# A change to a kernel

A Trainium2 kernel in raw Bass. Each change is traced through the code before it is run; then its result is given, and at the end why.

## The inputs

From the reference program:

~~~python
D_MODEL = 1024
BATCH = 1
SEQ = 256
DEPTH = 1
HEAD_DIM = 64
N_HEADS = 4
BRANCH_W = N_HEADS * HEAD_DIM
N_BRANCH = 4
Q_BLOCK = 128
CMP_BLOCK = 32
SEL_BLOCK = 64
SEL_TOPK = 16
NSA_WINDOW = 512
SWA_WINDOW = 128
SWA_KV_HEADS = 2
RET_CHUNK = 128
RMS_EPS = 1e-6
LN_EPS = 1e-5
NEG_INF = -1e30
TINY = 1e-30
FORCED_SCORE = 1e4
IN_WIDTHS = (
    BRANCH_W, 6 * HEAD_DIM, 3 * N_HEADS, BRANCH_W,
    BRANCH_W, SWA_KV_HEADS * HEAD_DIM, SWA_KV_HEADS * HEAD_DIM, BRANCH_W,
    BRANCH_W, BRANCH_W, BRANCH_W, BRANCH_W,
    BRANCH_W, BRANCH_W, BRANCH_W, BRANCH_W,
)
IN_W = sum(IN_WIDTHS)
IN_OFFSETS = tuple(int(v) for v in np.cumsum(IN_WIDTHS)[:-1])
DEPTH_2 = 2
N_A_LAYERS = DEPTH_2 // 2
N_B_LAYERS = DEPTH_2 - N_A_LAYERS
CONV_WIDTH = 31
DIFF_HEADS = 8
DIFF_HEAD_DIM = 64
DIFF_V_DIM = 2 * DIFF_HEAD_DIM
ROT_DIM = DIFF_HEAD_DIM // 4
ROPE_THETA = 500000.0
MEM_TOKENS = 256
MEM_HEADS = 4
MEM_HEAD_DIM = D_MODEL // MEM_HEADS
SUBLN_EPS = 1e-5
def setup_inputs(seed=0):
    out = dict(first_inputs(seed))
    for name, value in second_inputs(seed + 1).items():
        if name != "x":
            out[name + "_2"] = value
    return out
def setup_inputs(seed=0):
    import zlib
    import numpy as np
    out = dict(_drawn_inputs(seed))
    spreads = {}
    factors = {'b_ada': 3.063,
     'norm_g': 3.098,
     'cmp_pos': 8.0,
     'sink': 8.0,
     'norm_mix_2': 3.468,
     'norm_mem_2': 8.0,
     'norm_ffn_2': 3.117,
     'norm_final_2': 2.963,
     'conv_b_pw1_2': 5.93,
     'conv_ln_g_2': 2.907,
     'conv_ln_b_2': 5.5,
     'conv_b_pw2_2': 3.209,
     'kv_norm_2': 4.857,
     'diff_lambda_k1_2': 4.685,
     'diff_lambda_k2_2': 5.248,
     'diff_subln_g_2': 6.195}
    for name, (base, spread) in spreads.items():
        noise = np.random.default_rng([zlib.crc32(name.encode()), seed]).standard_normal(out[name].shape)
        drawn = base * np.exp(spread * noise) if base else spread * noise
        out[name] = jnp.asarray(drawn.astype(out[name].dtype))
    for name, factor in factors.items():
        out[name] = (out[name] * factor).astype(out[name].dtype)
    return out
~~~

## The kernel

This version passes the check below. Parts that the changes do not touch are left out, as marked.

~~~python
from contextlib import ExitStack
import numpy as np
import concourse.bass as bass
from concourse import mybir
F32 = mybir.dt.float32
F32R = mybir.dt.float32r
I32 = mybir.dt.int32
ALU = mybir.AluOpType
ACT = mybir.ActivationFunctionType
AX = mybir.AxisListType
P = 128
D = 1024
S = 256
NT = S // P
KT = D // P
# ... lines 16 to 27 left out
CK, CN = 4, 512
# ... lines 29 to 42 left out
N_VECTOR_ROWS = sum(n for *_, n in VECTORS.values())
# ... lines 44 to 94 left out
def weight_plan(w):
# ... lines 96 to 125 left out
    values = [chunk for c in range(0, D, CN) for chunk in chunks(w["mem_w_v_2"][0], KT, [(c, CN)])]
    plan.extend(values[:2])
# ... lines 128 to 147 left out
    plan.extend(values[2:])
# ... lines 149 to 189 left out
class Ring:
    def __init__(self, name, tensors):
        self.name, self.tensors, self.at, self.keys = name, tensors, {}, []
    def take(self, key):
        if key not in self.at:
            self.at[key] = len(self.keys)
            self.keys.append(key)
# ... lines 197 to 201 left out
    def before(self, key):
        i = self.at.get(key, 0) - len(self.tensors)
        return self.free(self.keys[i]) if i >= 0 else None
class Operand:
    def __init__(self, name, parts, before=None):
        self.name, (self.high, self.low, *parts), self.before = name, parts, before
# ... lines 208 to 214 left out
class Kernel:
    N_RAW, N_SPLIT = 4, 3
# ... lines 217 to 240 left out
    def pair(self, name, tiles, n=S, at=None):
        step = 4 * tiles * n
        return tuple(self.sb(f"{name}_{part}", [P, tiles, n], F32R, None if at is None else at + i * step)[:, :, :]
                     for i, part in enumerate(("high", "low")))
# ... lines 245 to 280 left out
    def layout(self):
# ... lines 282 to 292 left out
        self.H_mem, self.H_ffn = ([ops[f"{name}{layer}"] for layer in range(2)] for name in ("mem", "ffn"))
# ... lines 294 to 330 left out
        self.norms = {
            ("mem", 0): Norm(self, "mem0", self.H_mem[0]), ("ffn", 0): Norm(self, "ffn0", self.H_ffn[0]), ("after", 0): Norm(self, "kv", self.H_kv),
            ("q", 1): Norm(self, "q", self.H_q, "kv"), ("mem", 1): Norm(self, "mem1", self.H_mem[1]), ("ffn", 1): Norm(self, "ffn1", self.H_ffn[1]),
# ... lines 334 to 404 left out
def weave(tasks, fill=(), limit=3, ahead=False):
# ... lines 406 to 418 left out
    drain(fill)
def interleave(lane, queues, fill, spread=False, ahead=False):
# ... lines 421 to 438 left out
    while more or any(tasks or active for tasks, _, active in queues):
# ... lines 440 to 444 left out
        else:
            drain(row)
# ... lines 447 to 450 left out
        drain(row)
def drain(gen):
    for _ in gen:
        pass
# ... lines 455 to 472 left out
def vec_split(k, n, gate=True):
    if n < len(k.split):
        i, j = k.split[n], n % k.N_SPLIT
        raw, (high, low) = raw_of(k, i), parts_of(k, i, j)
        k.vec.wait_ge(("weights high", i), ("weights", i), ("multiplied", n - k.N_SPLIT) if n >= k.N_SPLIT else None)
        k.vec.eng.tensor_tensor(low, raw, high.bitcast(F32), ALU.subtract).then_inc(*k.vec.tells("weights_low", ("weights low", i)))
        if gate and i + 1 < len(k.plan) and k.plan[i + 1][2][0] == "gate":
            vec_modulation(k, *k.plan[i + 1][2])
def vec_modulation(k, name, n, first):
# ... lines 482 to 484 left out
    for j in range(CK):
# ... lines 486 to 491 left out
        else:
            V.eng.scalar_tensor_tensor(total, raw[:, j, :], number, total, ALU.mult, ALU.add).then_inc(
                *V.tells("modulations", (name, n), ("weights low", i)))
# ... lines 495 to 505 left out
def pe_block(k, key, x, tiles, items, order=None, inside={}, early={}):
    pe = k.pe
    for b in range(1 + max(i[0] for i in items)):
        k.product.take((key, b))
    if order is None:
        order = [(first, items) for first in range(0, tiles, CK)]
    else:
        order = [(first, [i for i in items if i[0] in mine]) for first, mine in order]
    started = set()
    for step, (first, part) in enumerate(order):
        i = pe.chunk
        high, low = parts_of(k, k.split[i], i % k.N_SPLIT)
        pe.wait_ge(("weights low", k.split[i]), x.ready(first // CK))
        n = 0
        for b, off, t, col, w in part:
            bank = k.product.of((key, b))
            if b not in started:
                pe.wait_ge(k.product.before((key, b)))
            for j, kt in enumerate(range(first, min(first + CK, tiles))):
                for xs, ws in ((x.low, high), (x.high, low), (x.high, high)):
                    if t is None:
                        a, r, wide = ws[:, j, col:col + P], xs[:, kt, :], S
                    else:
                        a, r, wide = xs[:, kt, t * P:(t + 1) * P], ws[:, j, col:col + w], w
                    mm = pe.eng.matmul(bank[:, off:off + wide], a, r, start=b not in started, stop=True, skip_group_check=True)
                    started.add(b)
                    n += 1
                    if (step, n) in early:
                        mm.then_inc(*pe.tells("products", early[step, n]))
                    if (step, n) in inside:
                        inside[step, n]()
                if pe.between and (t is not None or j % 2):
                    next(pe.between, None)
        pe.chunk += 1
        mm.then_inc(*pe.tells("products", ("products", key, step), ("products", key), ("multiplied", i), x.taken(first // CK)))
        yield step
def tokens(w=CN):
    return [(t, 0, t, 0, w) for t in range(NT)]
FEATURES = [(i // 2, S * (i % 2), None, P * i, P) for i in range(CK)]
def pe_apart(k, key, ring, x):
# ... lines 546 to 548 left out
    for step, first in enumerate(range(0, KT, CK)):
        i = pe.chunk
        pe.chunk += 1
        high, low = parts_of(k, k.split[i], i % k.N_SPLIT)
        pe.wait_ge(("weights low", k.split[i]), x.ready(step))
        for b in range(CK):
# ... lines 555 to 557 left out
            for j in range(CK):
                pe.eng.matmul(bank[:, :].rearrange("p (i n) -> p i n", n=S), high[:, j, column], x.parts[:, :, first + j, :], start=first + j == 0,
                              stop=True, skip_group_check=True)
                mm = pe.eng.matmul(bank[:, 0:S], low[:, j, column], x.high[:, first + j, :], start=False, stop=True, skip_group_check=True)
# ... lines 562 to 566 left out
def pe_columns(k, key, x, tiles, inside={}, early={}):
    return pe_block(k, key, x, tiles, tokens(), None, inside, early)
def pe_square(k, key, x, inside={}):
    return pe_block(k, key, x, KT, [(2 * n + t, 0, t, 0, CN) for n in range(2) for t in range(NT)],
                    [(first, (2 * n, 2 * n + 1)) for first in range(0, KT, CK) for n in range(2)], inside)
# ... lines 572 to 577 left out
def turned_views(k, key, x, tile0, t, n=CK):
    at = slice(tile0, tile0 + n)
    hi, lo = (v[:, at, t * P:(t + 1) * P] for v in (x.high, x.low))
# ... lines 581 to 585 left out
def vec_turn(k, key, x, tile0, t, n=CK, scale=None):
    hi, lo, ps = turned_views(k, key, x, tile0, t, n)
    k.vec.wait_ge(x.free(tile0 // CK), ("turned", key), ("operand high", key))
    if scale is None:
        low = k.vec.eng.tensor_tensor(lo, ps, hi.bitcast(F32), ALU.subtract)
    else:
        low = k.vec.eng.scalar_tensor_tensor(lo, ps, scale, hi.bitcast(F32), ALU.mult, ALU.subtract)
    low.then_inc(*k.vec.tells("operand_low", x.ready(tile0 // CK), k.small.free(key)))
# ... lines 594 to 603 left out
        g.wait_ge(g.last)
        g.eng.tensor_scalar(root, root, scale, None, ALU.mult).then_inc(*g.tells("roots", ("root", key)))
class Norm:
    def __init__(self, k, name, x=None, of=None):
        self.k, self.name, self.x, self.of = k, name, x, of or name
    def views(self, n, t):
        at = slice(n * CN, (n + 1) * CN)
        return self.k.X[:, t, at], self.k.HN[:, t, at], self.k.gains[0][:, at]
    def act(self, n, t):
        x, A, k = self.views(n, t)[0], self.k.act, self.k
        sums = k.stat(("sums", self.name), 2 * NT)
        i = n * NT + t
        A.wait_ge(A.last, ("x", self.of, n, t))
        A.eng.activation(k.junk[:, :], x, ACT.Square, accum_out=sums[:, i:i + 1]).then_inc(*A.tells("squares", ("squares", self.name)))
    def pool_finish(self):
        g, k = self.k.pool, self.k
        sums, mean = k.stat(("sums", self.name), 2 * NT), k.stat(("mean", self.name), NT)
        g.wait_ge(g.last, ("squares", self.name))
        g.eng.tensor_tensor(mean, sums[:, 0:NT], sums[:, NT:2 * NT], ALU.add).then_inc(*g.tells("pool_steps"))
        g.wait_ge(g.last)
        g.eng.tensor_scalar(mean, mean, 1.0 / D, RMS_EPS, ALU.mult, ALU.add).then_inc(*g.tells("pool_steps"))
        g.wait_ge(g.last)
        g.eng.tensor_tensor(self.roots(), mean, k.half[:, 0:NT], ALU.pow).then_inc(*g.tells("roots", ("root", self.name)))
    def roots(self):
        return self.k.stat(("roots", self.name), NT)
    def root(self, t):
        return self.roots()[:, t:t + 1]
    def pe_turn(self, n, b):
        k, key = self.k, (self.name, n, b)
        bank = k.small.take(key)
        k.pe.wait_ge(("x", self.of, n, 0), ("x", self.of, n, 1), k.small.before(key))
        for j in range(2):
            c = (CK * n + 2 * b + j) * P
            for t in range(NT):
                tr = k.pe.eng.transpose(bank[:, j * S + t * P:j * S + (t + 1) * P], k.X[:, t, c:c + P], k.ident)
        tr.then_inc(*k.pe.tells("turned", ("turned", key)))
    def pe_behind(self, step, n, places):
        return {(step, at): lambda b=b: self.pe_turn(n, b) for b, at in enumerate(places)}
    def turned(self, n, b):
        for j in range(2):
            f = CK * n + 2 * b + j
            yield self.x.high[:, f, :], self.x.low[:, f, :], self.k.small.of((self.name, n, b))[:, j * S:(j + 1) * S], self.k.vcol[self.name][:, f:f + 1]
    def act_turn(self, n):
        A = self.k.act
        for b in range(2):
            key = (self.name, n, b)
            A.wait_ge(self.x.free(n), ("turned", key))
            for hi, _, ps, gain in self.turned(n, b):
                A.eng.activation(hi, ps, ACT.Copy, scale=gain).then_inc(*A.tells("operand_high", ("operand high", key)))
    def act_squares(self, n):
        for t in range(NT):
            self.act(n, t)
    def vec_turn(self, n):
        V = self.k.vec
        for b in range(2):
            key = (self.name, n, b)
            V.wait_ge(self.x.free(n), ("turned", key), ("operand high", key))
            for hi, lo, ps, gain in self.turned(n, b):
                V.eng.scalar_tensor_tensor(lo, ps, gain, hi.bitcast(F32), ALU.mult, ALU.subtract).then_inc(
                    *V.tells("operand_low", self.x.ready(n), self.k.small.free(key)))
WIDE_PLACES, NARROW_PLACES = (9, 13), (16, 24)
def pe_add_to_x(k, key, x, norm, inside={}):
    for _ in pe_square(k, key, x, {**inside, **norm.pe_behind(3, 0, WIDE_PLACES)}):
        yield
def act_split_memory(k, layer, what):
    of, high = (k.mem_keys, k.keys_high) if what == "keys" else (k.mem_values, k.values_high)
    k.act.wait_ge(k.act.last, (f"mem {what}", layer))
    k.act.eng.activation(high[:, :, :], of[:, :, :], ACT.Copy).then_inc(*k.act.tells("memory_high", (f"{what} high", layer)))
def vec_split_memory(k, layer, what):
    of, high, low = (k.mem_keys, k.keys_high, k.keys_low) if what == "keys" else (k.mem_values, k.values_high, k.values_low)
# ... lines 674 to 680 stand in the diff
        if layer is not None and step in SPLIT_MEMORY:
            act_split_memory(k, layer, SPLIT_MEMORY[step])
        if step == 3:
            norm.act_turn(0)
            norm.act_squares(0)
        yield
def vec_add_to_x(k, key, norm, layer=None):
    for step in range(4):
        if step == 3:
            for t in range(NT):
                vec_add(k, (key, t), ("products", key, 2), norm, 0, t)
        vec_chunk(k)
        if layer is not None and step in SPLIT_MEMORY:
            vec_split_memory(k, layer, SPLIT_MEMORY[step])
        if step == 3:
            norm.vec_turn(0)
            for t in range(NT):
                vec_add(k, (key, 2 + t), ("products", key, 3), norm, 1, t)
        yield
def vec_add(k, bank, done, norm, n, t, scale=None, *ready):
    V, x, ps = k.vec, k.X[:, t, n * CN:(n + 1) * CN], k.product.of(bank)[:, :]
    V.wait_ge(done, *ready)
    if scale is None:
        add = V.eng.tensor_tensor(x, x, ps, ALU.add)
    else:
        add = V.eng.scalar_tensor_tensor(x, ps, scale, x, ALU.mult, ALU.add)
    add.then_inc(*V.tells("x_sums", ("x", norm.name, n, t), k.product.free(bank)))
ROWS = {"norm_g": 0, "shift": KT, "scale": 2 * KT}
def pool_condition(k):
    w, g = k.w, k.pool
    for name, vector in (("norm_g", w["norm_g"][0]), ("shift", w["b_ada"][0, 0:D]), ("scale", w["b_ada"][0, D:2 * D])):
        g.eng.dma_start(k.cond_rows[ROWS[name]:ROWS[name] + KT, :], vector.rearrange("(k p) -> k p", p=P)).then_inc(*k.landed("load_rows", "condition rows"))
    g.eng.memset(k.gate[:, :], 0.0).then_inc(*g.tells("pool_steps"))
    g.wait_ge(g.last)
    g.eng.dma_start(k.gate[0:1, :], w["b_ada"][0:1, 2 * D:3 * D]).then_inc(*k.landed("load_gate_bias", "gate bias"))
    pool_inverse_root(k, "first", k.stat(("sums", "first"), NT), D, RMS_EPS, "first squares")
    at = 0
    for source, row, n in VECTORS.values():
        vector = w[source] if row is None else w[source][row]
        g.eng.dma_start(k.vector_rows[at:at + n, :], vector.rearrange("(k p) -> k p", p=P)).then_inc(*k.landed("load_vectors", "vectors"))
        at += n
    g.ended("condition")
    g.wait_ge(*k.all_ended("condition"))
def pe_first_columns(k, q):
    key, sums = ("columns", q), modulation_sums(k, "first", q)
    bank = k.small.take(key)
    k.pe.wait_ge(("first", q), "common rest" if q == QUARTERS - 1 else "common", k.small.before(key))
    for j in range(4):
        mm = k.pe.eng.matmul(bank[:, j:j + 1], sums[:, j * P:(j + 1) * P], k.ones[:, 0:1], start=j == 0, stop=True, skip_group_check=True)
    mm.then_inc(*k.pe.tells("columns", key))
def pe_scale_and_turn_x(k):
    bank = k.small.take(("x", 0))
    k.pe.wait_ge("first diagonal", k.small.before(("x", 0)))
    for j in range(2):
        for t in range(NT):
            at = j * S + t * P
            mm = k.pe.eng.matmul(bank[:, at:at + P], k.X[:, t, j * P:(j + 1) * P], k.first_diagonal[:, t, :], start=at == 0, stop=True, skip_group_check=True)
    mm.then_inc(*k.pe.tells("turned", ("x turned", 0)))
def pe_turn_x(k, q):
    bank = k.small.take(("x", q))
    k.pe.wait_ge("scaled x", k.small.before(("x", q)))
    for j in range(2):
        for t in range(NT):
            c = (2 * q + j) * P
            tr = k.pe.eng.transpose(bank[:, j * S + t * P:j * S + (t + 1) * P], k.scaled_x[:, t, c:c + P], k.ident)
    tr.then_inc(*k.pe.tells("turned", ("x turned", q)))
def pe_warm(k, n):
    k.pe.wait_ge("zeros")
    for _ in range(n):
        k.pe.eng.matmul(k.product.tensors[-1][:, 0:S], k.zeros[:, 0:P], k.zeros[:, P:P + S], start=True, stop=True, skip_group_check=True)
# ... lines 751 to 763 left out
def pe_first_block(k):
    pe, begun = k.pe, set()
    items = [("d_qk", *item) for item in FEATURES] + [("d_vz", b, 0, t, CN, CN) for b, _, t, _, _ in tokens()]
    for name, b, *_ in items:
        k.product.take((name, b))
    for q in range(QUARTERS):
# ... lines 770 to 773 left out
        for n, (name, b, off, t, col, w) in enumerate(items):
            if n == CK:
                pe.wait_ge(("weights", k.split[i], "values"))
# ... lines 777 to 836 left out
def vec_first_low(k, q):
    V, at, of = k.vec, slice(q % 2 * 2, q % 2 * 2 + 2), slice(2 * q, 2 * q + 2)
    V.wait_ge(("first high", q))
    V.eng.tensor_tensor(k.H_first.low[:, of, :], k.whole[:, at, :], k.H_first.high[:, of, :].bitcast(F32), ALU.subtract).then_inc(
# ... lines 841 to 880 left out
def act_values(k, key, vt, zt, *ready):
    A, w_v, w_z, branch = k.act, vt.shape[-1], zt.shape[-1], key[0]
    for t in range(NT):
        bank = k.product.of((key, t))
        A.wait_ge(("products", key, 1), *ready)
        A.eng.activation(vt[:, t, :], bank[:, 0:w_v], ACT.Copy).then_inc(*A.tells("values", branch + "_v"))
        A.eng.activation(zt[:, t, :], bank[:, w_v:w_v + w_z], ACT.Tanh, scale=0.5).then_inc(*A.tells("values", (branch + "_z", t)))
# ... lines 888 to 933 left out
def pe_mix_keys(k, key, slot, v, h, done, values, *events):
    bank, vh, mm = k.small.take(key), slice(h * HD, (h + 1) * HD), k.pe.eng.matmul
    k.pe.wait_ge(done, values, k.small.before(key))
# ... lines 937 to 956 left out
def turned_y_views(k, branch):
    x = k.y_op[branch]
    hi, lo = (v.rearrange("p k (t n) -> p t k n", t=NT) for v in (x.high, x.low))
# ... lines 960 to 1083 left out
    sp, sums, after = turned.of(key), k.small.take(("c sums", h)), table(k, "after")
# ... lines 1085 to 1133 left out
def pe_softmax(k, name, q, kk_of, v_of, heads, t, queries, values):
# ... lines 1135 to 1145 left out
    pe.wait_ge(("turned rows", key), values, k.small.before((key, "mixed")))
# ... lines 1147 to 1217 left out
def pe_compressed(k):
# ... lines 1219 to 1234 left out
    b0, b1 = k.small.take("cmp keys"), k.small.take("cmp values")
    pe.wait_ge("cmp hidden", "cmp hidden 4", "cmp_w2", k.small.before("cmp keys"), k.small.before("cmp values"))
    pe.eng.matmul(b0[0:HD, 0:NC], k.cmp_w2[0:HD, :], hid[0:HD, :], start=True, stop=True).then_inc(*pe.tells("compressed", "cmp keys"))
    pe.eng.matmul(b1[0:NH * NC, 0:HD], hid4[HD:P, :], k.cmp_w2[HD:P, :], start=True, stop=True).then_inc(*pe.tells("compressed", "cmp values"))
    yield
    bank = k.small.take("cmp scores")
    pe.wait_ge("cmp keys copied", k.small.before("cmp scores"))
# ... lines 1242 to 1256 left out
    pe.wait_ge("cmp turned copied", "cmp values copied", k.small.before("cmp mixed"))
# ... lines 1258 to 1278 left out
def vec_compressed(k, y):
# ... lines 1280 to 1298 left out
    V.wait_ge("cmp keys")
    V.eng.tensor_scalar(kc[0:HD, :], k.small.of("cmp keys")[0:HD, 0:NC], 0.5, None, ALU.mult).then_inc(
        *V.tells("cmp_kv", "cmp keys copied", k.small.free("cmp keys")))
    V.wait_ge("cmp values", "block")
    V.eng.scalar_tensor_tensor(vc.rearrange("p (h d) -> p h d", d=HD), k.small.of("cmp values")[0:half, 0:HD].unsqueeze(1).broadcast_to((half, NH, HD)),
                               0.5, table(k, "block")[0:half, :].rearrange("p (h d) -> p h d", d=HD), ALU.mult, ALU.mult).then_inc(
        *V.tells("cmp_kv", "cmp values copied", k.small.free("cmp values")))
# ... lines 1306 to 1404 left out
def pe_branches(k):
    told = dict.fromkeys("abcd", 0)
    def fill():
        yield from pe_first_block(k)
        yield from pe_block(k, "c_qk", k.H_first, KT, FEATURES)
        yield from pe_columns(k, "c_vz", k.H_first, KT)
        yield from pe_block(k, "b_qk", k.H_first, KT, FEATURES[:3])
        yield from pe_block(k, "b_vz", k.H_first, KT, tokens(384))
        yield from pe_block(k, "a_vz", k.H_first, KT, tokens(2 * HD + 3 * NH + BW))
        yield from pe_block(k, "a_qk", k.H_first, KT, FEATURES)
# ... lines 1415 to 1539 left out
def pe_first_output(k):
    for n in range(D // CN):
        drain(pe_merge_branch(k, ORDER[-1], n))
# ... lines 1543 to 1546 left out
    drain(pe_square(k, "w_out", k.H_merged))
# ... lines 1548 to 1569 left out
def vec_first_output(k):
    V = k.vec
    k.fills["vec"] = vec_chunks(k, 8)
    for n in range(D // CN):
        drain(vec_merge_branch(k, ORDER[-1], n))
    for n in range(2):
        next(k.fills["vec"])
        vec_turn_merged(k, n)
    squares, means, roots = k.stat("first_squares", 4 * NT), k.stat("first_means", 2 * NT), k.two_roots
    s4 = squares.rearrange("p (s n t) -> p s n t", s=2, n=2)
    m1, m2, inverse = means[:, 0:NT], means[:, NT:2 * NT], k.stat("first_inverse", NT)
    blocks = [(n, t, slice(n * CN, (n + 1) * CN)) for n in range(2) for t in range(NT)]
    def normed(n):
        for _, t, at in blocks[NT * n:NT * n + NT]:
            V.wait_ge(V.last, ("first gain", 1))
            V.eng.tensor_tensor(k.HN[:, t, at], k.X[:, t, at], k.gains[1][:, at], ALU.mult).then_inc(*V.tells("gained"))
    for _ in range(3):
        vec_chunk(k)
    for n, t, at in blocks:
        bank, x, hn = ("w_out", 2 * n + t), k.X[:, t, at], k.HN[:, t, at]
        V.wait_ge(("products", "w_out", n + 2), "layer gate")
        V.eng.tensor_tensor(hn, k.product.of(bank)[:, :], k.gate[:, at], ALU.mult).then_inc(*V.tells("vec_steps", k.product.free(bank)))
        V.wait_ge(V.last)
        V.eng.tensor_tensor(x, x, hn, ALU.add).then_inc(*V.tells("x_sums", ("first x", 0, n, t)))
        if (n, t) == (0, NT - 1):
            vec_chunk(k)
    for n, t, at in blocks:
        x = k.X[:, t, at]
        V.wait_ge(("first gain", 0), ("first squared", 0, n, t))
        V.eng.tensor_tensor(x, x, k.gains[0][:, at], ALU.mult).then_inc(*V.tells("x_sums", ("first x", 1, n, t)))
    V.wait_ge(("first squares", 0))
    V.eng.tensor_tensor(m1, s4[:, 0, 0, :], s4[:, 0, 1, :], ALU.add).then_inc(*V.tells("vec_steps"))
    V.wait_ge(V.last)
    V.eng.tensor_scalar(m1, m1, 1.0 / D, RMS_EPS, ALU.mult, ALU.add).then_inc(*V.tells("first_means", ("first mean", 0)))
    V.wait_ge(V.last)
    V.eng.reciprocal(inverse, m1).then_inc(*V.tells("vec_steps"))
    normed(0)
    V.wait_ge(("first squares", 1))
    V.eng.tensor_tensor(m2, s4[:, 1, 0, :], s4[:, 1, 1, :], ALU.add).then_inc(*V.tells("vec_steps"))
    V.wait_ge(V.last)
    V.eng.tensor_tensor(m2, m2, inverse, ALU.mult).then_inc(*V.tells("vec_steps"))
    V.wait_ge(V.last)
    V.eng.tensor_scalar(m2, m2, 1.0 / D, RMS_EPS, ALU.mult, ALU.add).then_inc(*V.tells("first_means", ("first mean", 1)))
    normed(1)
    V.wait_ge(("first root", 0), ("first root", 1))
    V.eng.tensor_tensor(roots[:, NT:2 * NT], roots[:, 0:NT], roots[:, NT:2 * NT], ALU.mult).then_inc(*V.tells("two_roots", "two roots"))
    V.ended("first")
    V.wait_ge(*k.all_ended("first"))
def pe_memory_keys(k, layer, inside=({}, {}), in_values=({}, {})):
    for n in range(D // CN):
        yield from pe_block(k, ("keys", layer, n), k.mem_op, KT, FEATURES, inside=inside[n])
    for n in range(D // CN):
        yield from pe_columns(k, ("values", layer, n), k.mem_op, KT, in_values[n])
def act_keys_out(k, layer, n):
    A, key = k.act, ("keys", layer, n)
    for b in range(2):
        A.wait_ge(A.last, ("products", key, 1))
        A.eng.activation(k.mem_keys[:, 4 * n + 2 * b:4 * n + 2 * b + 2, :], k.product.of((key, b))[:, :].rearrange("p (k n) -> p k n", n=S),
                         ACT.Copy).then_inc(*A.tells("memory_kv", ("mem keys", layer), k.product.free((key, b))))
def act_values_out(k, layer, n):
    A, key = k.act, ("values", layer, n)
    A.wait_ge(("products", key, 1))
    for t in range(NT):
        A.eng.activation(k.mem_values[:, t, n * CN:(n + 1) * CN], k.product.of((key, t))[:, :], ACT.Copy).then_inc(
            *A.tells("memory_kv", ("mem values", layer), k.product.free((key, t))))
def act_memory_keys(k, layer, inside={}):
    for out in (act_keys_out, act_values_out):
        for n in range(D // CN):
            for step in range(2):
                act_chunk(k)
                if out is act_keys_out and (n, step) in inside:
                    inside[n, step]()
                if step:
                    out(k, layer, n)
                yield
# ... lines 1645 to 1660 stand in the diff
        (1, 8): lambda: pe_memory_mix(k, layer, 2), (1, 14): lambda: pe_memory_mix(k, layer, 3)}))
    pe.ended(("memory", layer))
def pe_memory_scores(k, layer, h):
    key, pe = ("mem", layer, h), k.pe
    bank = k.small.take((key, "scores"))
    pe.wait_ge(("mem q", layer, h), ("keys split", layer), k.small.before((key, "scores")))
    for t in range(NT):
        for j in range(MHT):
            kt = h * MHT + j
            for n, (q, keys) in enumerate(((k.q_low, k.keys_high), (k.q_high, k.keys_low), (k.q_high, k.keys_high))):
                mm = pe.eng.matmul(bank[:, t * S:(t + 1) * S], q[:, kt, t * P:(t + 1) * P], keys[:, kt, :],
                                   start=t + j + n == 0, stop=True, skip_group_check=True)
    mm.then_inc(*pe.tells("scores", ("scores", key)))
def pe_memory_turn(k, layer, h):
    key, pe = ("mem", layer, h), k.pe
    bank, s = k.small.take((key, "turned")), k.rows.of(key)[:, :].rearrange("p (t n) -> p t n", t=NT)
    pe.wait_ge(("shares", key), k.small.before((key, "turned")))
    for i, (j, t) in enumerate((j, t) for j in range(2) for t in range(NT)):
        tr = pe.eng.transpose(bank[:, i * P:(i + 1) * P], s[:, t, j * P:(j + 1) * P], k.ident)
    tr.then_inc(*pe.tells("turned", ("turned", key), k.rows.free(key)))
def pe_memory_mix(k, layer, h):
    key, pe = ("mem", layer, h), k.pe
    bank, (high, low) = k.small.take((key, "mixed")), shares_parts(k, layer, h)
    pe.wait_ge(("shares split", key), ("values split", layer), k.small.before((key, "mixed")))
    for f in range(MHT):
        c = (h * MHT + f) * P
        for j in range(2):
            for n, (values, p) in enumerate(((k.values_low, high), (k.values_high, low), (k.values_high, high))):
                mm = pe.eng.matmul(bank[:, f * S:(f + 1) * S], values[:, j, c:c + P], p[:, j, :],
                                   start=f + j + n == 0, stop=True, skip_group_check=True)
    mm.then_inc(*pe.tells("mixed", ("mixed", key), k.turned.free(key)))
def memory_q_views(k, layer, h):
    at = slice(2 * h, 2 * h + 2)
    return k.q_high[:, at, :], k.q_low[:, at, :], k.product.of((("mem q", layer, h // 2), h % 2))[:, :].rearrange("p (k n) -> p k n", n=S)
def act_memory_q(k, layer, h):
    A, (high, _, ps) = k.act, memory_q_views(k, layer, h)
    A.wait_ge(("products", ("mem q", layer, h // 2), 1))
    A.eng.activation(high, ps, ACT.Copy).then_inc(*A.tells("memory_q", ("mem q high", layer, h)))
def vec_memory_q(k, layer, h):
    V, (high, low, ps) = k.vec, memory_q_views(k, layer, h)
    V.wait_ge(("mem q high", layer, h))
    V.eng.tensor_tensor(low, ps, high.bitcast(F32), ALU.subtract).then_inc(
# ... lines 1703 to 1709 stand in the diff
    A.wait_ge(A.last, ("turned", key), k.turned.before(key))
    A.eng.activation(shares_parts(k, layer, h)[0], k.small.of((key, "turned"))[:, :].rearrange("p (j n) -> p j n", n=S), ACT.Copy).then_inc(
        *A.tells("turned_rows", ("shares high", key)))
def vec_memory_turned(k, layer, h):
    V, key = k.vec, ("mem", layer, h)
    high, low = shares_parts(k, layer, h)
    V.wait_ge(("shares high", key), k.turned.before(key))
    V.eng.tensor_tensor(low, k.small.of((key, "turned"))[:, :].rearrange("p (j n) -> p j n", n=S), high.bitcast(F32), ALU.subtract).then_inc(
        *V.tells("turned_low", ("shares split", key), k.small.free((key, "turned"))))
def act_memory_exp(k, layer, h):
    A, key, scales = k.act, ("mem", layer, h), k.stat(("scales", layer), NT)
    s = k.rows.of(key)[:, :].rearrange("p (t n) -> p t n", t=NT)
    ps = k.small.of((key, "scores"))[:, :].rearrange("p (t n) -> p t n", t=NT)
    neg, sums = k.stat(("neg", key), NT), k.stat(("sums", key), NT)
    A.wait_ge(("tops", key), ("scales", layer), k.rows.before(key))
    for t in range(NT):
        A.eng.activation(s[:, t, :], ps[:, t, :], ACT.Exp, bias=neg[:, t:t + 1], scale=scales[:, t:t + 1], accum_out=sums[:, t:t + 1]).then_inc(
            *A.tells("exps", ("exp", key), k.small.free((key, "scores"))))
def act_memory(k, layer):
    A, norm = k.act, k.norms["mem", layer]
    def turned(h):
        act_memory_turned(k, layer, h)
    act_chunk(k)
# ... lines 1733 to 1754 stand in the diff
    act_attended(k, layer, 2)
    act_attended(k, layer, 3)
    drain(out)
    A.ended(("memory", layer))
    A.wait_ge(*k.all_ended(("memory", layer)))
def attended_views(k, layer, h):
    o, at = k.o_mem[layer], slice(h * MHT, (h + 1) * MHT)
    return o.high[:, at, :], o.low[:, at, :], k.small.of((("mem", layer, h), "mixed"))[:, :].rearrange("p (k n) -> p k n", n=S)
def act_attended(k, layer, h):
    hi, _, ps = attended_views(k, layer, h)
    k.act.wait_ge(("mixed", ("mem", layer, h)))
    k.act.eng.activation(hi, ps, ACT.Copy).then_inc(*k.act.tells("operand_high", ("attended high", layer, h)))
def vec_attended(k, layer, h):
    hi, lo, ps = attended_views(k, layer, h)
    k.vec.wait_ge(("mixed", ("mem", layer, h)), ("attended high", layer, h))
    k.vec.eng.tensor_tensor(lo, ps, hi.bitcast(F32), ALU.subtract).then_inc(
        *k.vec.tells("operand_low", k.o_mem[layer].ready(h // 2), k.small.free((("mem", layer, h), "mixed"))))
def vec_memory_tops(k, layer, h):
    V, key = k.vec, ("mem", layer, h)
    k.rows.take(key)
    ps = k.small.of((key, "scores"))[:, :].rearrange("p (t n) -> p t n", t=NT)
    top, neg = k.stat(("top", key), NT), k.stat(("neg", key), NT)
    V.wait_ge(("scores", key))
    V.eng.tensor_reduce(top, ps, AX.X, ALU.max).then_inc(*V.tells("vec_steps"))
    V.wait_ge(V.last, ("scales", layer))
    V.eng.tensor_tensor(neg, top, k.stat(("neg scales", layer), NT), ALU.mult).then_inc(*V.tells("tops", ("tops", key)))
def vec_memory_shares(k, layer, h):
    V, key = k.vec, ("mem", layer, h)
    s, sums, inv = k.rows.of(key)[:, :].rearrange("p (t n) -> p t n", t=NT), k.stat(("sums", key), NT), k.stat(("inv", key), NT)
    V.wait_ge(("exp", key))
    V.eng.reciprocal(inv, sums).then_inc(*V.tells("vec_steps"))
    V.wait_ge(V.last)
    V.eng.tensor_tensor(s, s, inv.unsqueeze(2).broadcast_to((P, NT, S)), ALU.mult).then_inc(*V.tells("shares", ("shares", key)))
def vec_memory(k, layer):
    V = k.vec
    norm, scale = k.norms["mem", layer], (D // MH) ** -0.5
# ... lines 1791 to 1796 stand in the diff
    V.wait_ge(V.last)
    V.eng.tensor_scalar(neg_scales, norm.roots(), -scale, None, ALU.mult).then_inc(*V.tells("scales", ("scales", layer)))
    vec_memory_q(k, layer, 0)
    vec_memory_q(k, layer, 1)
    vec_chunk(k)
    vec_memory_tops(k, layer, 0)
    vec_memory_tops(k, layer, 1)
# ... lines 1804 to 1821 stand in the diff
    vec_attended(k, layer, 2)
    vec_attended(k, layer, 3)
    drain(out)
    V.ended(("memory", layer))
    V.wait_ge(*k.all_ended(("memory", layer)))
def pool_memory(k, layer):
    k.norms["mem", layer].pool_finish()
    k.pool.ended(("memory", layer))
    k.pool.wait_ge(*k.all_ended(("memory", layer)))
FULL = FF // CN
def pe_feed(k, layer):
    pe, norm, H, hidden = k.pe, k.norms["ffn", layer], k.H_ffn[layer], k.hidden[layer]
    wide2 = FEATURES + [(b + 2, *item) for b, *item in FEATURES]
    for step in pe_block(k, ("both", layer), H, KT, wide2, [(first, banks) for first in range(0, KT, CK) for banks in ((0, 1), (2, 3))],
                         norm.pe_behind(0, 1, NARROW_PLACES)):
        if step == 1:
            key = ("ffn roots", layer)
            bank = k.small.take(key)
            pe.wait_ge(("ffn diagonal", layer), k.small.before(key))
            pe.eng.matmul(bank[:, 0:S], k.ones, k.ffn_diagonal[:, :, :].rearrange("p t n -> p (t n)"), start=True, stop=True).then_inc(
                *pe.tells("spread", key))
    for n in range(1, FULL):
        drain(pe_apart(k, ("ffn gate", layer, n), k.product, H))
        drain(pe_apart(k, ("ffn up", layer, n), k.small, H))
    drain(pe_block(k, ("ffn last", layer), H, KT, FEATURES))
    after = k.norms["after", layer]
    for n in range(D // CN):
        early = {((FT - 1) // CK, 3 * ((FT - 1) % CK + 1)): ("first tokens", layer)} if n == 1 and not after.x else {}
        for step in pe_columns(k, ("down", layer, n), hidden, FT, early=early):
            if n == 1 and step == 0 and after.x:
                for b in range(2):
                    after.pe_turn(0, b)
        if n == 0:
            pe.ended(("down", layer))
    pe.mark(("ffn end", layer))
def mid_view(slot, b):
    return slot[:, 2 * b:2 * b + 2, :]
def act_feed(k, layer, beside=None):
    A, norm, beside = k.act, k.norms["ffn", layer], iter(beside or ())
    def gates(n, banks):
        slot = k.mids.of((layer, n))
        for b in range(len(banks)):
            at = mid_view(slot, b)
            A.wait_ge(("scaled", layer, n, b))
            A.eng.activation(at, at, ACT.Silu).then_inc(*A.tells("gated", ("gated", layer, n, b)))
    def ups(n, nb):
        slot = k.mids.of((layer, n))
        for b in range(nb):
            f = CK * n + 2 * b
            A.wait_ge(("hidden", layer, f))
            A.eng.activation(k.hidden[layer].high[:, f:f + 2, :], mid_view(slot, b), ACT.Copy).then_inc(
                *A.tells("operand_high", ("hidden high", layer, f)))
    for step in range(4):
        act_chunk(k)
        if step == 0:
            norm.act_turn(1)
            norm.act_squares(1)
        if step == 2:
            gates(0, (0, 1))
        if step == 3:
            ups(0, 2)
    next(beside, None)
    for n in range(1, FULL):
        act_chunk(k)
        if n > 1:
            ups(n - 1, 2)
        act_chunk(k)
        act_chunk(k)
        gates(n, (0, 1))
        act_chunk(k)
# ... lines 1892 to 1897 left out
    after = k.norms["after", layer]
# ... lines 1899 to 1911 left out
def vec_feed(k, layer, beside=None):
# ... lines 1913 to 1920 left out
    def ups(n, done, banks):
        slot = k.mids.of((layer, n))
        for b, bank in enumerate(banks):
            f, hidden = CK * n + 2 * b, k.hidden[layer]
            at, ps = mid_view(slot, b), k.product.of(bank)[:, :].rearrange("p (k n) -> p k n", n=S)
            hi, lo = hidden.high[:, f:f + 2, :], hidden.low[:, f:f + 2, :]
# ... lines 1927 to 1946 left out
    def ups_of_last(n):
# ... lines 1948 to 1957 left out
        for b in range(2):
            f, at = CK * n + 2 * b, mid_view(slot, b)
            V.wait_ge(("hidden", layer, f), ("hidden high", layer, f))
            V.eng.tensor_tensor(hidden.low[:, f:f + 2, :], at, hidden.high[:, f:f + 2, :].bitcast(F32), ALU.subtract).then_inc(
# ... lines 1962 to 1994 left out
    after = k.norms["after", layer]
# ... lines 1996 to 2012 left out
    after = k.norms["after", layer]
# ... lines 2014 to 2057 left out
def pe_gated(k, f):
# ... lines 2059 to 2067 left out
    mm.then_inc(*pe.tells("products", ("products", key), ("weights low", i), k.H_conv.taken(0), k.H_conv.taken(1)))
# ... lines 2069 to 2083 left out
def pe_conv(k):
# ... lines 2085 to 2113 left out
    drain(fill)
    pe.ended("conv")
    drain(pe_add_to_x(k, "pw2", k.H_ln, k.norms["mem", 0]))
# ... lines 2117 to 2122 left out
def act_conv(k):
# ... lines 2124 to 2205 left out
    drain(fill)
    A.ended("conv")
    drain(act_add_to_x(k, k.norms["mem", 0], 0))
    A.wait_ge(*k.all_ended("conv"))
def vec_conv(k):
# ... lines 2211 to 2297 left out
    for h in range(2):
# ... lines 2299 to 2302 left out
        V.eng.tensor_tensor(o.low[:, at, :], y[:, at, :], o.high[:, at, :].bitcast(F32), ALU.subtract).then_inc(*V.tells("operand_low", o.ready(h)))
    drain(fill)
    V.ended("conv")
    drain(vec_add_to_x(k, "pw2", k.norms["mem", 0], 0))
# ... lines 2307 to 2405 left out
def pe_differential(k):
# ... lines 2407 to 2421 left out
    def fill():
# ... lines 2423 to 2432 left out
        drain(project)
    filling = fill()
    drain(queries(0))
    next(filling)
    pe.wait_ge(("k heads", 1), "diff values")
# ... lines 2438 to 2475 left out
def act_differential(k):
# ... lines 2477 to 2488 left out
    for step in range(4):
# ... lines 2490 to 2495 left out
        if step >= 2:
            n = step - 2
            for t in range(NT):
                bank = ("w_v", 2 * n + t)
                A.wait_ge(("root", "kv"), ("products", "w_v", step))
                A.eng.activation(k.vals[:, t, n * CN:(n + 1) * CN], k.product.of(bank)[:, 0:CN], ACT.Copy, scale=k.norms["after", 0].root(t)).then_inc(
                    *A.tells("diff_values", "diff values", k.product.free(bank)))
# ... lines 2503 to 2509 left out
    def fill():
# ... lines 2511 to 2536 left out
        drain(project)
# ... lines 2538 to 2574 left out
def vec_differential(k):
# ... lines 2576 to 2599 left out
    def fill():
# ... lines 2601 to 2610 left out
        drain(project)
    filling = fill()
    drain(queries(0))
# ... lines 2614 to 2702 left out
def sp_program(k):
# ... lines 2704 to 2708 left out
    values = None
    for i, (pieces, _, into) in enumerate(k.plan):
        if into == ("whole", 0):
            sp.eng.dma_start(k.common[:, rest], w["common_constants"][:, rest]).then_inc(*k.landed("load_common_rest", "common rest"))
        if into[0] == "whole":
# ... lines 2714 to 2717 left out
            values = i, n, slot[:, :, CN:2 * CN], pieces[1][0]
        else:
            n = k.raw_at[i]
            slot = chunk_view(k, k.w_raw[n % k.N_RAW], i)
            sp.wait_ge(("weights low", k.in_raw[n - k.N_RAW]) if n >= k.N_RAW else None)
# ... lines 2723 to 2735 left out
            if values:
                of, n, dst, src = values
                sp.eng.dma_start(dst, src).then_inc(*k.landed(f"load_values{n}", ("weights", of, "values")))
                values = None
# ... lines 2740 to 2779 left out
    arrays.update(common_constants=common, first_constants=first)
# ... lines 2781 to 2787 left out
~~~

## The check

Each version is built for the chip and then run in the instruction-level simulator with its race detector on. The run must end, and the outputs must be finite and agree with the reference within bounds. A version can fail by a data race, a semaphore race, a deadlock, NaN or inf, wrong values, a read of memory that it has not written, or a refusal by the build. The simulator fills memory that was never written with NaN and refuses most reads of bytes that still belong to an earlier tile.

## Change 1, to the kernel above

~~~diff
--- before.py
+++ after.py
@@ -674,7 +674,7 @@
     k.vec.wait_ge((f"{what} high", layer))
     k.vec.eng.tensor_tensor(low[:, :, :], of[:, :, :], high[:, :, :].bitcast(F32), ALU.subtract).then_inc(
         *k.vec.tells("memory_low", (f"{what} split", layer)))
-SPLIT_MEMORY = {1: "keys", 2: "values"}
+SPLIT_MEMORY = {1: "keys"}
 def act_add_to_x(k, norm, layer=None):
     for step in range(4):
         act_chunk(k)
@@ -1645,16 +1645,12 @@
 def pe_memory(k, layer):
     pe, norm = k.pe, k.norms["mem", layer]
     drain(pe_block(k, ("mem q", layer, 0), k.H_mem[layer], KT, FEATURES, inside=norm.pe_behind(0, 1, NARROW_PLACES)))
-    second = pe_block(k, ("mem q", layer, 1), k.H_mem[layer], KT, FEATURES)
-    next(second)
-    pe_memory_scores(k, layer, 0)
-    pe_memory_scores(k, layer, 1)
-    drain(second)
-    pe_memory_turn(k, layer, 0)
-    pe_memory_turn(k, layer, 1)
-    pe_memory_scores(k, layer, 2)
+    drain(pe_block(k, ("mem q", layer, 1), k.H_mem[layer], KT, FEATURES, inside={
+        (0, 20): lambda: pe_memory_scores(k, layer, 0), (0, 32): lambda: pe_memory_scores(k, layer, 1),
+        (1, 24): lambda: pe_memory_turn(k, layer, 0), (1, 36): lambda: pe_memory_turn(k, layer, 1)}))
     pe_memory_mix(k, layer, 0)
     pe_memory_mix(k, layer, 1)
+    pe_memory_scores(k, layer, 2)
     pe_memory_scores(k, layer, 3)
     drain(pe_add_to_x(k, ("mem out", layer), k.o_mem[layer], k.norms["ffn", layer], {
         (0, 12): lambda: pe_memory_turn(k, layer, 2), (0, 22): lambda: pe_memory_turn(k, layer, 3),
@@ -1703,7 +1699,7 @@
         *V.tells("memory_q_low", ("mem q", layer, h), k.product.free((("mem q", layer, h // 2), h % 2))))
 def shares_parts(k, layer, h):
     high = k.turned.of(("mem", layer, h))[:, :].bitcast(F32R).rearrange("p (j n) -> p j n", n=S)
-    return high, k.H_mem[layer].low[:, CK + h % 2 * 2:CK + h % 2 * 2 + 2, :]
+    return high, k.H_mem[layer].low[:, h % 2 * 2:h % 2 * 2 + 2, :]
 def act_memory_turned(k, layer, h):
     A, key = k.act, ("mem", layer, h)
     k.turned.take(key)
@@ -1733,22 +1729,23 @@
     norm.act_turn(1)
     norm.act_squares(1)
     act_chunk(k)
+    act_split_memory(k, layer, "values")
     act_memory_q(k, layer, 0)
     act_memory_q(k, layer, 1)
     act_chunk(k)
     act_memory_exp(k, layer, 0)
     act_memory_exp(k, layer, 1)
     act_chunk(k)
-    act_memory_q(k, layer, 2)
     turned(0)
     turned(1)
+    act_memory_q(k, layer, 2)
     act_memory_q(k, layer, 3)
+    act_attended(k, layer, 0)
+    act_attended(k, layer, 1)
     act_memory_exp(k, layer, 2)
-    act_attended(k, layer, 0)
     out = act_add_to_x(k, k.norms["ffn", layer])
+    act_memory_exp(k, layer, 3)
     next(out)
-    act_attended(k, layer, 1)
-    act_memory_exp(k, layer, 3)
     turned(2)
     turned(3)
     next(out)
@@ -1791,6 +1788,7 @@
     vec_chunk(k)
     norm.vec_turn(1)
     vec_chunk(k)
+    vec_split_memory(k, layer, "values")
     scales, neg_scales = k.stat(("scales", layer), NT), k.stat(("neg scales", layer), NT)
     V.wait_ge(V.last, ("root", norm.name))
     V.eng.tensor_scalar(scales, norm.roots(), scale, None, ALU.mult).then_inc(*V.tells("vec_steps"))
@@ -1804,18 +1802,18 @@
     vec_memory_shares(k, layer, 0)
     vec_memory_shares(k, layer, 1)
     vec_chunk(k)
-    vec_memory_q(k, layer, 2)
     vec_memory_turned(k, layer, 0)
     vec_memory_turned(k, layer, 1)
+    vec_memory_q(k, layer, 2)
     vec_memory_q(k, layer, 3)
-    vec_memory_tops(k, layer, 2)
-    vec_memory_shares(k, layer, 2)
     vec_attended(k, layer, 0)
     vec_attended(k, layer, 1)
+    vec_memory_tops(k, layer, 2)
     vec_memory_tops(k, layer, 3)
+    vec_memory_shares(k, layer, 2)
+    vec_memory_shares(k, layer, 3)
     out = vec_add_to_x(k, ("mem out", layer), k.norms["ffn", layer])
     next(out)
-    vec_memory_shares(k, layer, 3)
     vec_memory_turned(k, layer, 2)
     vec_memory_turned(k, layer, 3)
     next(out)
~~~

### Trace

1. The hunks, in order.
- `SPLIT_MEMORY` loses `2: "values"`: the residual add before the memory stage no longer splits `mem_values` into `values_high` and `values_low`.
- `pe_memory`: scores 0/1 and turns 0/1 become `inside` hooks of the second "mem q" block. Scores 2 moves after mixes 0/1. The `small` order changes.
- `shares_parts`: the low shares move from tiles 4..7 to tiles 0..3 of `H_mem[layer].low`.
- `act_memory`: gains the values split. q(2) comes after turned(0/1), attended 0/1 come before exp 2, and exp 3 comes before the first `next(out)`.
- `vec_memory`: gains the matching split before `scales`.
- `vec_memory`, later: turned 0/1 precede q 2/3, attended 0/1 precede tops 2/3, and shares 3 precedes the first `next(out)`.

2. Do the hooks fire? `FEATURES` has four items, and each step runs 4 items x 4 tiles x 3 products = 48 matmuls. Keys (0,20), (0,32), (1,24), (1,36) all lie within 1..48 of steps 0 and 1. Each hook has its own local `mm` or `tr`, so the final `mm.then_inc(*pe.tells("products", ...` still attaches to the block's matmul. Hook matmuls write `small` banks, while the open block accumulates in `product` banks. The Trainium skill's PSUM page confines `first_mm` clearing to the written bank and quadrants, so the open sums keep their bits.

3. Are the low shares written over live q input? Step 0 of the second block reads tiles 0..3 of `H_mem.low`, and step 1 reads tiles 4..7. Turn 0 is issued at (1,24), after all 48 matmuls of step 0. `vec_memory_turned` waits `("shares high", key)`, which ACT gives after `("turned", key)`. The Trainium skill's TensorE page says matmuls start and complete in program order, so the transposes' increments follow step 0's reads. Step 1 may still be running, but it reads tiles 4..7, while heads 0 and 1 write tiles 0,1 and 2,3. The old offset would have collided here; the new one is disjoint.

4. Reuse by heads 2 and 3: tiles 0,1 and 2,3 again. Mixes 0 and 1 are the last readers and tell `k.turned.free(key)`. Before head 2 writes, turn 2 is issued at `(0, 12)` of "mem out", behind both mixes on PE, and `("turned", key)` carries that order through ACT to `vec_memory_turned`. Even without counting the `turned` ring's slots, the order stands.

5. Can the next normalised operand overwrite these tiles too soon? `norm.vec_turn(0)` for "ffn" writes tiles 0..3 of `H_ffn`. Suppose that storage is shared with `H_mem`: the write waits `("turned", key)` from step 3 of "mem out", at places 9 and 13, while mixes 2 and 3 are issued at (1,8) and (1,14). PE order puts the readers first. Tiles 4..7 of ffn are turned only in the feed, after the memory barrier.

6. Could `o_mem` share storage with `H_mem`? Attended 0/1 fill `o_mem` tiles 0..3, which step 0 of "mem out" reads until its end, while head 2's low shares may be written after (0,12). If the two shared bytes, that would race. The layout that places `o_mem` is left out. The printed lines name them as separate operands, so this stays a residual risk and no finding.

7. The small ring. The new take order is N0, N1 (norm turns), s0, s1, t0, t1, m0, m1, s2, s3, t2, t3, m2, m3, F0, F1. Its tensor count is left out; a four-slot ring would give:
- t0, t1 reuse N0, N1, freed by `norm.vec_turn(1)` before the vector engine reaches q.
- m0, m1 reuse s0, s1, freed by exp 0/1, which precede shares 0/1 and hence the turns.
- s2, s3 reuse t0, t1, freed by vector turned 0/1, which mixes 0/1 already need.
- t2, t3 reuse m0, m1, freed by attended 0/1, which precede tops 2 on the vector engine.
- m2, m3 reuse s2, s3, freed by exp 2/3; F0, F1 reuse t2, t3, freed by turned 2/3.
No slot waits on later work. With four slots, moving scores 2 behind the mixes is consistent with this.

8. Deadlock in the first half. Number the six chunks from the stage's start c0..c5, assuming calls and blocks line up. After block 0 (c0, c1), ACT runs q0, q1, c2, exp 0, exp 1, c3. The vector engine runs q0, q1, c2, tops 0, tops 1, shares 0, shares 1, c3. PE step 0 needs c2, given before tops 0 is awaited. Scores 0 and 1 inside step 0 need q 0/1 and the key split, both earlier. Tops and exps then proceed with PE free to go on. Step 1 needs c3, which comes after shares 1, which needs exp 1, which needs scores 1 at (0,32). No edge points from scores to step 1. `vec_split` waits `("multiplied", n - k.N_SPLIT)` with `N_SPLIT = 3`, so c3 needs only c0. A lead of one chunk would need c1, also done.

9. The second half. PE: turns 0/1, end of block, mixes 0/1, scores 2/3, "mem out". ACT: turned 0/1, q 2/3, attended 0/1, exp 2, exp 3, c4, turned 2/3, c5, attended 2/3. Vector: turned 0/1, q 2/3, attended 0/1, tops 2/3, shares 2/3, c4, turned 2/3, c5, attended 2/3.
Turned 0/1 need only PE's (1,24) and (1,36). q 2/3 need the block's end. Attended 0/1 need mixes, which need the shares split and values split. Tops 2/3 need scores 2/3, issued right after. `out = act_add_to_x(...)` only creates a generator, so exp 3 precedes c4. Vector shares 3 needs that exp 3. PE step 0 of "mem out" needs c4 and attended 1; its hooks need shares 2/3, already issued. Step 1 with mixes 2/3 needs c5, after turned 3. Steps 2 and 3 need attended 2/3 and the drained chunks. No cycle.

10. The row slots: exp 2/3 wait `k.rows.before(key)`. Rows are freed by `pe_memory_turn`, and turns 0/1 precede scores 2/3 on PE, so two slots suffice. `rows.take` keeps the order 0,1,2,3.

11. The delayed values split. ACT waits `(f"mem {what}", layer)`, produced by `act_values_out`, and writes `values_high`; the vector engine waits for `values high`, writes `values_low` and tells `values split`. `pe_memory_mix` is the first printed reader and waits on that name. ACT does the split before q(0), and the vector engine does it before its own q(0), so neither waits on the other's later work. The keys split stays at step 1, so scores still find `keys split`. Each of `memory_high` and `memory_low` is raised on one engine in the order keys, values.

12. Does `mem_values` live long enough? Its reads now end inside the memory stage, before `V.ended(("memory", layer))`, and both engines wait at the barrier after it. ACT's q(0) may write `q_high` while the vector split still reads `mem_values`; that is harmful only if they share bytes. The placement is left out, and no printed line makes them alias.

13. PSUM pairs. Vector tops and ACT exp on one scores bank are ordered by `tops`. Attended ACT and vector reads are ordered by `attended high`. q 2/3 share no bank with each other, and each vector read waits for the ACT read. New operands keep their types; `F32R` SBUF views stay on PE, ACT and the vector engine.

14. The printed lines give no certain fault. The riskiest access is the low shares in tiles 0..3 during the second q block, closed by turn 0 at `(1, 24)` after step 0's last read. What remains is unseen storage sharing of `o_mem` or `mem_values`, which would show as a race. The forecast is a pass.

Verdict before the run: it passes the check (chance of passing: 69 in 100).

### Result

The version passed the check. It also gave the right result on a Trainium2 chip.

## Why change 1 passed

A near version failed with a data race:

~~~text
RaceCondition: Single-core race (core 0)
WRITE(H_51) without proper synchronization with prior op READ(H_51) which is PE instruction #2192, but this WRITE is only synchronized with PE instructions through #2175.
Prior Instruction I-4958 :  PE Matmult out=[dt.float32@product3_set+256:[[512, 128], [1, 256]]] in=[dt.float32r@H_51_set+3072:[[4096, 128], [1, 256]], dt.float32r@w_high2_64_set+384:[[2056, 128], [1, 128]]] start_tensor_calc=False stop_tensor_calc=True tile_size=(128, 128) tile_position=(0, 0) 
[cut]
~~~

From that version to this one:

~~~diff
--- before.py
+++ after.py
@@ -1700,5 +1700,5 @@
 def shares_parts(k, layer, h):
     high = k.turned.of(("mem", layer, h))[:, :].bitcast(F32R).rearrange("p (j n) -> p j n", n=S)
-    return high, k.H_mem[layer].low[:, CK + h % 2 * 2:CK + h % 2 * 2 + 2, :]
+    return high, k.H_mem[layer].low[:, h % 2 * 2:h % 2 * 2 + 2, :]
 def act_memory_turned(k, layer, h):
     A, key = k.act, ("mem", layer, h)
~~~

The riskiest point is the storage for heads 0 and 1's low shares while the second "mem q" block still runs. Its step 1 reads `x.low` tiles 4..7, and turn 0 sits inside it at `(1, 24)`. The vector write is ordered behind that turn, through `("turned", key)` and `("shares high", key)`, but not behind the step's remaining matmuls. The new slice `h % 2 * 2` uses tiles 0..3, whose last reads, in step 0, precede the turn. The Trainium skill says matmuls start and complete in program order.

The near version kept `CK + h % 2 * 2`, so head 0 wrote tiles 4 and 5. Its message reads `H_51_set+3072` with row 4096. Taken as 256-element tiles, high before low, that is low tile 4. Weight offset 384 and product offset 256 select the fourth feature item, so it is matmul 37 of step 1. After turn 0's last transpose come 12 matmuls, four transposes of turn 1, then this matmul: 17 instructions, exactly 2192 - 2175. The write is therefore very likely head 0's `vec_memory_turned`; the message does not name it.

The rule comes from the code: a semaphore raised by a mid-block transpose orders nothing issued after it.

The trace in hindsight. The forecast was right, and step 3 decided it: it found that the old offset "would have collided here" and that the new tiles were last read in step 0. The near version's message confirms that collision. Step 7 rests on a guessed four-slot `small` ring, step 10 on a guessed two-slot `rows` ring, and step 8 on an assumed matching of chunks to blocks. Steps 6 and 12 left storage sharing open because the placement is left out. The passing run shows no race from `o_mem` or `mem_values` in the simulator, and the chip run gave the right result.

To carry over. When a scratch write is tied to an instruction hooked inside a matmul block, list the operand tiles that the block still reads after the hook, and check that the scratch lies only in tiles whose last read is issued before it.
